# A change to a kernel

A Trainium2 kernel in Tile. Each change is traced through the code before it is run; then its result is given, and at the end why.

## The inputs

From the reference program:

~~~python
D_MODEL = 1024
BATCH = 1
SEQ = 256
DEPTH = 2
DEC_BATCH = 8
DEC_SEQ = 8
PAST_LEN = 256
PAGE_SIZE = 128
D_MIX = D_MODEL
HEAD_DIM = 64
D_ATT = (3 * D_MIX) // 8
D_REC = (3 * D_MIX) // 8
D_CONV = D_MIX - D_ATT - D_REC
N_HEADS_ATT = D_ATT // HEAD_DIM
N_HEADS_REC = D_REC // HEAD_DIM
DILATED_BRANCHES = ((128, 1), (512, 4), (2048, 16))
WIN_MAX = max(w for w, _ in DILATED_BRANCHES)
ROPE_THETA = 10000.0
CONV_WIDTH = 3
D_FF = -(-8 * D_MODEL // (3 * 256)) * 256
D_IN_PROJ = 3 * D_ATT + 4 * D_REC + 3 * D_CONV
Q_BLOCK = 128
REC_CHUNK = 64
NORM_EPS = 1e-6
kernel_name = 'hymba_dilated_hgrn2_shortconv_step'
_drawn_inputs = setup_inputs
def setup_inputs(seed: int = 0) -> dict:
    key = jax.random.key(seed)
    ks = jax.random.split(key, 20)
    wbuf = min(WIN_MAX, PAST_LEN)
    f32 = jnp.float32
    nrm = lambda k, s: jax.random.normal(k, s, f32)
    return {
        'x_prompt': nrm(ks[0], (BATCH, SEQ, D_MODEL)),
        'x_sample': nrm(ks[1], (DEC_BATCH, DEC_SEQ, D_MODEL)),
        'cache_k': nrm(ks[2], (DEPTH, DEC_BATCH, wbuf, N_HEADS_ATT, HEAD_DIM)),
        'cache_v': nrm(ks[3], (DEPTH, DEC_BATCH, wbuf, N_HEADS_ATT, HEAD_DIM)),
        'state_hgrn': 0.5 * nrm(ks[4], (DEPTH, DEC_BATCH, N_HEADS_REC, HEAD_DIM, HEAD_DIM)),
        'state_conv': nrm(ks[5], (DEPTH, DEC_BATCH, CONV_WIDTH - 1, D_CONV)),
        'c_prompt': nrm(ks[6], (BATCH, D_MODEL)),
        'c_sample': nrm(ks[7], (DEC_BATCH, D_MODEL)),
        'w_ada': 0.5 * D_MODEL ** -0.5 * nrm(ks[8], (DEPTH, D_MODEL, 6 * D_MODEL)),
        'b_ada': 0.01 * nrm(ks[9], (DEPTH, 6 * D_MODEL)),
        'w_in': D_MODEL ** -0.5 * nrm(ks[10], (DEPTH, D_MODEL, D_IN_PROJ)),
        'conv_w': CONV_WIDTH ** -0.5 * nrm(ks[11], (DEPTH, CONV_WIDTH, D_CONV)),
        'conv_b': 0.01 * nrm(ks[12], (DEPTH, D_CONV)),
        'hgrn_lb_logits': 0.5 * nrm(ks[13], (DEPTH, D_REC)),
        'hgrn_norm_w': 1.0 + 0.01 * nrm(ks[14], (DEPTH, D_REC)),
        'w_out': D_MIX ** -0.5 * nrm(ks[15], (DEPTH, D_MIX, D_MODEL)),
        'w_ffn_in': D_MODEL ** -0.5 * nrm(ks[16], (DEPTH, D_MODEL, 2 * D_FF)),
        'w_ffn_out': D_FF ** -0.5 * nrm(ks[17], (DEPTH, D_FF, D_MODEL)),
        'final_norm_w': 1.0 + 0.01 * nrm(ks[18], (D_MODEL,)),
    }
def setup_inputs(seed=0):
    import zlib
    import numpy as np
    out = dict(_drawn_inputs(seed))
    spreads = {}
    factors = {}
    for name, (base, spread) in spreads.items():
        noise = np.random.default_rng([zlib.crc32(name.encode()), seed]).standard_normal(out[name].shape)
        drawn = base * np.exp(spread * noise) if base else spread * noise
        out[name] = jnp.asarray(drawn.astype(out[name].dtype))
    for name, factor in factors.items():
        out[name] = (out[name] * factor).astype(out[name].dtype)
    return out
~~~

## The kernel

This version passes the check below. Parts that the changes do not touch are left out, as marked.

~~~python
from contextlib import ExitStack
import numpy as np
import concourse.bass as bass
import concourse.tile as tile
from concourse import mybir
from concourse._compat import with_exitstack
FT = mybir.dt.float32
FR = mybir.dt.float32r
I32 = mybir.dt.int32
AF = mybir.ActivationFunctionType
OP = mybir.AluOpType
AX = mybir.AxisListType
DEPTH, DM, SEQ, NB, DS, PAST = 2, 1024, 256, 8, 8, 256
NS = NB * DS
T = SEQ + NS
KT = DM // 128
HD = 64
DA = 384
DC = 256
NP = 3
DFF = 2816
KF = DFF // 128
DIN = 3 * DA + 4 * DA + 3 * DC
EPS = 1e-6
LEVELS = 7
RING, WSP = 7, 4
SLOT = 1024
QA, KA, VA, QR, FRG, IR, GR, BC, CC, XC = 0, 3, 6, 9, 12, 15, 18, 21, 23, 25
WIN_TILES = [t + i for t, n in ((FRG, 3), (QR, 3), (IR, 3), (KA, 3), (QA, 3), (VA, 3), (GR, 3), (CC, 2), (XC, 2), (BC, 2))
             for i in range(n)]
# ... lines 31 to 37 stand in the diff
    plan = []
    def ada(n):
        for _ in range(n):
            plan.append(next(units))
    for l in range(DEPTH):
        n = len(WIN_TILES)
        if l == 0:
            for b in range(4):
                plan += [("ada0", b, h) for h in range(4)]
                plan += [("w0", b, j) for j in range(2)]
# ... lines 48 to 54 stand in the diff
        for i in range(KT):
            plan.append(("wout", l, i))
# ... lines 57 to 66 stand in the diff
@with_exitstack
def trunk(ctx, tc, A):
    nc = tc.nc
    PS = bass.MemoryType.PSUM
    pinned = {"tensor"}
    class Engine:
        def __init__(self, name):
            self.name, self.engine = name, getattr(nc, name)
        def __getattr__(self, op):
            f = getattr(self.engine, op)
            def call(*args, **kw):
                r = f(*args, **kw)
                if self.name in pinned:
# ... lines 80 to 82 left out
    V, S, G, P, D = (Engine(n) for n in ("vector", "scalar", "gpsimd", "tensor", "sync"))
    consts = ctx.enter_context(tc.tile_pool(name="consts", bufs=1))
    ring = ctx.enter_context(tc.tile_pool(name="ring", bufs=RING))
    wsp = ctx.enter_context(tc.tile_pool(name="wsp", bufs=WSP))
    work = ctx.enter_context(tc.tile_pool(name="work", bufs=2))
    psum = ctx.enter_context(tc.tile_pool(name="psum", bufs=1, space=PS))
    def ps_mm():
        return psum.tile([128, 512], FT, name="mm", tag="mm", bufs=3)
    def ps_s(shape):
        return psum.tile(list(shape), FT, name="s", tag="s", bufs=2)
    def bank_s():
        return ps_s([128, 512])
    def ps_t(shape):
        return psum.tile(list(shape), FT, name="t", tag="t", bufs=2)
    def ps_a(shape):
        return psum.tile(list(shape), FT, name="a", tag="a", bufs=1)
    def tmp(n=T):
        t = work.tile([128, T], FT, name="tmp", tag="tmp", bufs=5)
        return t[:, :n]
    def slot(e):
        kind, l, i = e
        if kind == "wfo":
            k0, n = WFO_PARTS[i % 4]
            o = 128 * (i // 4 * KF + k0)
            return A["wfo"][l, 128 * o:128 * (o + 128 * n)].rearrange("(p n) -> p n", p=128), 128 * n
        if kind == "w0":
            j0, j1 = START[i]
# ... lines 110 to 119 stand in the diff
        i = state["split"]
        assert i < state["load"], i
        raw, n = raws.pop(i), slot(items[i])[1]
        hi = wsp.tile([128, SLOT], FR, name="whi")
        lo = wsp.tile([128, SLOT], FR, name="wlo")
        state["out"] += 1
        S.activation(hi[:, :n], raw[:, :n], AF.Copy)
        ready[i] = (hi, lo)
        state["split"] += 1
        def low():
            V.tensor_tensor(lo[:, :n], raw[:, :n], hi[:, :n], op=OP.subtract)
            state["freed"] += 1
        return low
    def pump():
# ... lines 134 to 144 stand in the diff
                state["load"] += 1
                did = True
            i = state["split"]
            if i < min(state["load"], state["hold"]):
                if items[i][0] in ("ada", "ada0"):
                    state["split"] += 1
                    did = True
                elif state["out"] < WSP:
                    split()()
                    did = True
            if not did:
                return
    def next_kind():
        return items[state["take"]][0] if state["take"] < len(items) else None
    def take_raw():
        pump()
        i = state["take"]
# ... lines 162 to 168 stand in the diff
        while next_kind() in ("ada", "ada0"):
            cluster()
        pump()
        i = state["take"]
        assert items[i][0] == kind, (items[i], kind)
        state["take"] += 1
        return ready.pop(i)
    def free(n=1):
# ... lines 177 to 206 stand in the diff
            cluster()
        flush()
    cT = consts.tile([128, KT, 32], FT, name="cT")
    x = consts.tile([128, KT, T], FT, name="x")
    C = {}
    def split_cols(t, cols):
        c = 0
        for name, n in cols:
            C[name] = t[:, c:c + n]
            c += n
    early_cols = [("ident", 128), ("fold", 36), ("fold0", 18), ("bada", DEPTH * 48), ("logits", 2 * NP)]
    early = consts.tile([128, sum(n for _, n in early_cols)], FT, name="early")
    split_cols(early, early_cols)
    ident, fold, fold0 = C["ident"], C["fold"], C["fold0"]
    bada = C["bada"].rearrange("p (l t) -> p l t", l=DEPTH)
    logits = C["logits"].rearrange("p (l c) -> p l c", l=2)
    sil = consts.tile([128, KT, 32], FT, name="sil")
    mod = [consts.tile([128, 48, 9], FT, name=f"mod{l}") for l in range(DEPTH)]
    ada_ps = {}
    def ada_step():
        e, raw = take_raw()
# ... lines 228 to 233 stand in the diff
            k = 2 * h + j % 2 if kind == "ada0" else h
            P.matmul(ps[32 * j:32 * j + 32, :], sil[:, k, :], raw[:, 256 * j:256 * j + 256],
                     start=first, stop=last, skip_group_check=True)
        free_raw(e)
        if not last:
            return None
        bank = ada_ps[0]
        def copy():
            sb = tmp(256)
            S.activation(sb, ps, AF.Copy)
            return lambda: end(sb)
        def end(sb):
            fd = fold0 if kind == "ada0" else fold
            n = fd.shape[1]
            pt = bank[:, 256:256 + 2 * n].rearrange("p (j b) -> p j b", b=9)
            for s in range(2):
                P.matmul(pt.rearrange("p (j s) b -> p s j b", s=2)[:, s], sb[:, 128 * s:128 * s + 128],
                         fd.rearrange("p (j b) -> p j b", b=9), start=True, stop=True, skip_group_check=True)
            if kind == "ada0":
                groups = [(0, 2 * u, 0, 1, 0.0), (0, 8 + 2 * u, 1, 2, 1.0)]
            else:
                l, part = ADA_UNITS[u]
                groups = [(l, 8 * part, 0, 4, 1.0 if part in (1, 4) else 0.0)]
            for l, t0, j0, j1, one in groups:
                n = 2 * (j1 - j0)
                bb = bada[:, l, t0:t0 + n, None].to_broadcast([128, n, 9])
                V.scalar_tensor_tensor(mod[l][:, t0:t0 + n, :], pt[:, 2 * j0:2 * j1], one, bb, op0=OP.add, op1=OP.add)
        return copy
    def run_ada(n=99):
        ends = []
        while n and next_kind() in ("ada", "ada0"):
            end = ada_step()
            if end:
                ends.append(end)
            n -= 1
        return ends
    ones = consts.tile([128, 128], FT, name="ones")
    V.memset(ones, 1.0)
    bones = consts.tile([128, 128], FT, name="bones")
    V.memset(bones, 0.0)
    for i in (0, 64):
        V.memset(bones[i:i + 64, i:i + 64], 1.0)
    eps = consts.tile([128, 1], FT, name="eps")
    V.memset(eps, EPS)
    junk = consts.tile([128, 1], FT, name="junk")
# ... lines 279 to 282 left out
        (whi, wlo), (xhi, xlo) = w, xs
        P.matmul(out, whi, xhi, start=start, stop=False)
        P.matmul(out, whi, xlo, start=False, stop=False)
        P.matmul(out, wlo, xhi, start=False, stop=stop)
    def mtile(kind, xs, order=None, bank=None, last=False):
        pieces = cut(take(kind), KT)
        ps = (bank or ps_mm)()
# ... lines 290 to 295 left out
    def take3(kind):
        return [cut(take(kind), KT) for _ in range(3)]
# ... lines 298 to 310 left out
    def start():
        begin()
        begin_sum()
        m = Modulation(0, begin_rb(), 0, 8)
        m.us_norm(V, 0, 2)
        def block(b, fold, low):
            fold()
            ka, kb = 2 * b, 2 * b + 1
# ... lines 319 to 327 stand in the diff
            m.us_low(ka, kb + 1)
            low()
            m.scaled(kb)
            m.high(kb)
            m.low(kb)
            split()()
            pump()
        for _ in range(3):
            ada_step()
        fold = ada_step()()
        warm(2)
        block(0, fold, split())
        banks = [ps_mm() for _ in range(3)] + [bank_s(), bank_s(), ps_t([128, 512]), ps_t([128, 512])]
        warm(5, banks[-1])
        for b in range(4):
# ... lines 343 to 345 left out
                pieces += [[(hi[:, c:c + 128], lo[:, c:c + 128]) for c in (256 * j, 256 * j + 128)]
                           for j in range(j1 - j0)]
            todo = []
            for j0, j1 in START:
                for i in range(2):
                    k = 2 * b + i
# ... lines 352 to 358 stand in the diff
                        if n == at[i]:
                            copy = ada_step()
                    if n == at[3]:
                        fold, low = copy(), split()
                    if n == at[4]:
                        block(b + 1, fold, low)
                P.matmul(banks[j][:, :T], w, a, start=k == 0 and x_part == w_part == 0, stop=k == KT - 1 and w_part == 1)
            state["out"] -= 2
            if b == 1:
                lower_bounds()
        state["hold"] = len(items)
        pump()
        return banks
    def hilo(hi, lo, src):
        S.activation(hi, src, AF.Copy)
        V.tensor_tensor(lo, src, hi, op=OP.subtract)
    sums = {}
    def add_square(k):
        if k == 0:
            sums["acc"] = work.tile([128, T], FT, name="sqacc", bufs=1)
            S.activation(sums["acc"], x[:, 0], AF.Square)
        elif k < KT - 1:
            sq = tmp()
            S.activation(sq, x[:, k], AF.Square)
            G.tensor_tensor(sums["acc"], sums["acc"], sq, op=OP.add)
        else:
            table(AF.Abs_reciprocal_sqrt, x[:, KT - 2, 0:1])
            sums["last"] = tmp()
            S.activation(sums["last"], x[:, k], AF.Square)
    def inv_rms(y, ps, width):
        S.activation(y, ps, AF.Abs_reciprocal_sqrt, bias=eps, scale=1.0 / width)
        t = tmp()
        V.scalar_tensor_tensor(t, ps, EPS * width, y, op0=OP.add, op1=OP.mult)
        V.scalar_tensor_tensor(t, t, -0.5 / width, y, op0=OP.mult, op1=OP.mult)
        V.scalar_tensor_tensor(y, t, 1.5, y, op0=OP.add, op1=OP.mult)
    def table(func, dep):
        S.activation(junk, dep, func)
    def per_seq(l, t):
        return mod[l][:, t, 1:9, None].to_broadcast([128, NB, DS])
    def seqs(ap):
        return ap.rearrange("p (b t) -> p b t", b=NB)
    hh = consts.tile([128, KT, T], FR, name="hh")
    hl = consts.tile([128, KT, T], FR, name="hl")
    h = [(hh[:, k], hl[:, k]) for k in range(KT)]
    class Modulation:
        def __init__(self, l, rb, sh, sc):
            self.l, self.rb, self.sh, self.sc, self.ts = l, rb, sh, sc, {}
        def scaled(self, k):
            self.ts[k] = tmp(SEQ)
            V.scalar_tensor_tensor(self.ts[k], x[:, k, :SEQ], mod[self.l][:, self.sc + k, 0:1], self.rb[:, :SEQ],
                                   op0=OP.mult, op1=OP.mult)
        def high(self, k):
            S.activation(hh[:, k, :SEQ], self.ts[k], AF.Identity, bias=mod[self.l][:, self.sh + k, 0:1], scale=1.0)
        def low(self, k):
            V.scalar_tensor_tensor(hl[:, k, :SEQ], self.ts[k], mod[self.l][:, self.sh + k, 0:1], hh[:, k, :SEQ],
                                   op0=OP.add, op1=OP.subtract)
        def us_seq(self, E, src, part, k0, k1, op):
            E.tensor_tensor(us_all[:, k0:k1].rearrange("p k (b t) -> p k b t", b=NB),
                            src[:, k0:k1].rearrange("p k (b t) -> p k b t", b=NB),
                            mod[self.l][:, part + k0:part + k1, 1:9, None].to_broadcast([128, k1 - k0, NB, DS]), op=op)
        def us_scale(self, E, k0, k1, first=False):
            self.us_seq(E, x[:, :, SEQ:] if first else us_all, self.sc, k0, k1, OP.mult)
        def us_shift(self, E, k0, k1):
            self.us_seq(E, us_all, self.sh, k0, k1, OP.add)
        def us_norm(self, E, k0, k1, first=True):
            E.tensor_tensor(us_all[:, k0:k1], x[:, k0:k1, SEQ:] if first else us_all[:, k0:k1],
                            self.rb[:, None, SEQ:].to_broadcast([128, k1 - k0, NS]), op=OP.mult)
        def us_high(self, k0, k1):
            S.activation(hh[:, k0:k1, SEQ:], us_all[:, k0:k1], AF.Copy)
        def us_low(self, k0, k1):
            V.tensor_tensor(hl[:, k0:k1, SEQ:], us_all[:, k0:k1], hh[:, k0:k1, SEQ:], op=OP.subtract)
    us_all = consts.tile([128, KT, NS], FT, name="us_all")
    def norm(finish, l=None, sh=None, sc=None, kind=None):
        pinned.update(("vector", "scalar"))
# ... lines 433 to 439 stand in the diff
        ps = ps_t([128, T])
        P.matmul(ps, ones, sums["acc"], start=True, stop=False)
        P.matmul(ps, ones, sums["last"], start=False, stop=True)
# ... lines 443 to 449 stand in the diff
            m.us_shift(V, 0, 2)
            m.us_high(0, 2)
            m.scaled(1)
            m.low(0)
            m.us_low(0, 2)
            m.high(1)
            m.low(1)
            m.us_norm(G, 2, KT, first=False)
            m.us_shift(G, 2, KT)
            folds = [end() for end in ends]
        free()
        pinned.difference_update(("vector", "scalar"))
        if not kind:
            return m.rb
        def before(k):
            if k > 1:
                m.scaled(k)
# ... lines 467 to 472 left out
            if k == 1:
                for done in folds:
                    done()
            if k == KT - 1:
                table(AF.Silu if kind == "wfi" else AF.Sigmoid, hl[:, k, 0:1].bitcast(FT))
        return group, before
    def residual(l, g, m, ps):
        t = work.tile([128, NS], FT, name="rt")
        V.tensor_tensor(seqs(t), seqs(ps[:, SEQ:T]), per_seq(l, g + m), op=OP.mult)
        V.scalar_tensor_tensor(x[:, m, :SEQ], ps[:, :SEQ], mod[l][:, g + m, 0:1], x[:, m, :SEQ],
                               op0=OP.mult, op1=OP.add)
        V.tensor_tensor(x[:, m, SEQ:], x[:, m, SEQ:], t, op=OP.add)
        add_square(m)
    def warm(n, bank=None):
# ... lines 487 to 494 stand in the diff
        D.dma_start(early, A["early"])
        pump()
        S.activation(sil, cT, AF.Silu)
        table(AF.Abs_reciprocal_sqrt, sil[:, 0, 0:1])
        sums["sq"] = [work.tile([128, T], FT, name="sqacc", bufs=1)] + [tmp() for _ in range(4)]
        sums["sq"] += [wsp.tile([128, SLOT], FR, name="whi")[:, :T].bitcast(FT) for _ in range(3)]
        for k, sq in enumerate(sums["sq"]):
            if k in (2, 4, 6):
                V.tensor_tensor(sq, x[:, k], x[:, k], op=OP.mult)
            else:
                S.activation(sq, x[:, k], AF.Square)
    def begin_sum():
        sums["ps"] = ps_t([128, T])
        for k, sq in enumerate(sums["sq"]):
            P.matmul(sums["ps"], ones, sq, start=k == 0, stop=k == KT - 1)
    def begin_rb():
        rb = work.tile([128, T], FT, name="rstd", bufs=1)
        inv_rms(rb, sums["ps"], DM)
        return rb
    late_cols = [("cos", T), ("sin", T), ("Bp", 384), ("Bs", PAST + 32), ("bmask", NB), ("sel", 64),
                 ("convw", DEPTH * 8), ("normw", DEPTH * NP), ("fnw", KT)]
    late = consts.tile([128, sum(n for _, n in late_cols)], FT, name="late")
    masks = consts.tile([128, LEVELS, 64], I32, name="masks")
    split_cols(late, late_cols)
    cos, sin, Bp, Bs, bmask, fnw = (C[n] for n in ("cos", "sin", "Bp", "Bs", "bmask", "fnw"))
    sel = C["sel"].rearrange("p (h c) -> p h c", h=2)
    convw = C["convw"].rearrange("p (l j i) -> p l j i", l=DEPTH, j=2)
    normw = C["normw"].rearrange("p (l c) -> p l c", l=DEPTH)
    AT = consts.tile([128, 2, 2, NP, 128], FT, name="AT")
    G.memset(AT, 0.0)
    ATs = consts.tile([128, NP, 64], FT, name="ATs")
    G.memset(ATs, 0.0)
# ... lines 527 to 549 left out
    def hgrn(l, mp, q, f, kk, iv, ivs, s0, o, active, done):
        def level(i, Qt, Kt, sample):
            E, O = ps_s([128, 2, NP, 64]), ps_s([128, 2, NP, 64])
# ... lines 553 to 583 left out
        def sample_outputs(so):
            d = ps_t([128, NP, NS])
            for p in range(NP):
                for hp in range(2):
                    P.matmul(d[heads(hp), p, :], ivs[heads(hp), p, :], ATs[heads(hp), p, :], start=p == 0, stop=False,
                             skip_group_check=True)
# ... lines 590 to 617 left out
        V.tensor_tensor(Q, q, f, op=OP.mult)
# ... lines 619 to 623 left out
        for i in range(1, 9):
# ... lines 625 to 627 left out
            elif i == 7:
                E, O = ps_s([128, 2, NP, 64]), ps_s([128, 2, NP, 64])
# ... lines 630 to 635 left out
            else:
                cross = mp.tile([128, 2, NP, 128], FT, name="cross", tag="f", bufs=1)
                E, O = ps_s([128, NP, 128]), ps_s([128, NP, 128])
# ... lines 639 to 689 left out
        def out(d, c, n):
            V.tensor_copy(o[:, :, c:c + n], d)
            S.activation(osq[:, :, c:c + n], d, AF.Square)
# ... lines 693 to 743 left out
        G.tensor_tensor(rot, rot, sin, op=OP.mult)
        V.tensor_tensor(dst, dst, rot, op=OP.add)
# ... lines 746 to 758 left out
    def attention(l, q, k, v, vs, mix, active, softmaxes_done):
        with tc.tile_pool(name=f"att{l}", bufs=2) as mp:
# ... lines 761 to 767 left out
            def scores(i):
                kind, g, p = units[i]
# ... lines 770 to 787 left out
            def flip(i):
                kind, g, p = units[i]
# ... lines 790 to 805 left out
            def values(i):
                kind, g, p = units[i]
# ... lines 808 to 830 left out
            def place(i):
                kind, g, p = units[i]
                if kind == "p":
                    return
                pt = ps_t([128, 128])
                P.transpose(pt, po[i], ident)
                hi, lo = mix[p]
                c = SEQ + 32 * g
# ... lines 839 to 848 left out
            for i in range(n + 4):
# ... lines 850 to 855 left out
                if 0 <= i - 3 < n:
                    while VA + 2 not in active:
                        yield
                    values(i - 3)
                    if i - 3 >= NP:
                        cached(Vc, "Vc", i - 1)
                if i - 4 >= 0:
                    place(i - 4)
                if i == n:
                    softmaxes_done()
# ... lines 866 to 875 stand in the diff
            gs = mp.tile([128, NP, T], FT, name="gs")
            cc = mp.tile([128, 2, T], FT, name="cc")
            v = mp.tile([128, 2, DA], FT, name="v")
            vs = mp.tile([128, DA], FT, name="vs")
            G.memset(vs[64:128], 0.0)
            o = mp.tile([128, NP, T], FT, name="o")
            hstack = ExitStack()
            hpool = hstack.enter_context(tc.tile_pool(name=f"hgrn{l}", bufs=1))
            s0 = hpool.tile([128, NP, NB, 64], FT, name="s0")
            q = hpool.tile([128, NP, T], FT, name="q", tag="Qr", bufs=2)
            f = hpool.tile([128, NP, T], FT, name="f", tag="f", bufs=1)
            kk = hpool.tile([128, NP, T], FT, name="kk", tag="Kr", bufs=2)
            iv = hpool.tile([128, 2, DA], FT, name="iv")
            ivs = hpool.tile([128, NP, 64], FT, name="ivs")
            def later(t, src, dst=None):
                first = t
                while len(first.shape) > 2:
                    first = first[:, 0]
                G.tensor_copy(first[:, 0:1], hl[:, KT - 1, 0:1].bitcast(FT))
                D.dma_start(t if dst is None else dst, src)
            def conv(j):
                w = convw[:, l, j]
                for dst, tap in ((cc[:, j, :SEQ], lambda i: up[:, j, i:i + SEQ]),
                                 (seqs(cc[:, j, SEQ:]), lambda i: us[:, j, :, i:i + DS])):
                    V.tensor_scalar(dst, tap(0), w[:, 0:1], w[:, 3:4], op0=OP.mult, op1=OP.add)
                    for i in (1, 2):
                        V.scalar_tensor_tensor(dst, tap(i), w[:, i:i + 1], dst, op0=OP.mult, op1=OP.add)
            def feature_out(t, ps):
                if FRG <= t < FRG + 3:
                    p = t - FRG
                    S.activation(f[:, p], ps[:, :T], AF.Sigmoid)
                    S.activation(kk[:, p], ps[:, :T], AF.Sigmoid, scale=-1.0)
# ... lines 908 to 914 left out
                elif GR <= t < GR + 3:
                    S.activation(gs[:, t - GR], ps[:, :T], AF.Copy)
                elif IR <= t < IR + 3:
                    token_major(t - IR, ps, iv, iv_samples, iv_done)
                elif VA <= t < VA + 3:
                    token_major(t - VA, ps, v, v_samples, v_done)
                elif CC <= t < CC + 2:
                    S.activation(cc[:, t - CC], ps[:, :T], AF.Copy)
                elif XC <= t < XC + 2:
                    j = t - XC
                    V.tensor_tensor(up[:, j, 2:], cc[:, j, :SEQ], ps[:, :SEQ], op=OP.mult)
                    V.tensor_tensor(us[:, j, :, 2:], seqs(cc[:, j, SEQ:]), seqs(ps[:, SEQ:T]), op=OP.mult)
                    conv(j)
                else:
                    j = t - BC
                    oc = tmp()
                    V.tensor_tensor(oc, cc[:, j], ps[:, :T], op=OP.mult)
                    hilo(*mix[6 + j], oc)
            def gate_rec():
                r = nc.scalar.activation(gs, gs, AF.Silu)
                tc.keep_in_program_order(r)
                for p in range(NP):
                    V.scalar_tensor_tensor(o[:, p], o[:, p], normw[:, l, p:p + 1], gs[:, p], op0=OP.mult, op1=OP.mult)
                    hilo(*mix[3 + p], o[:, p])
            def token_major(p, ps, dst, samples, done):
                a = gs[:, p]
                S.activation(a, ps[:, :T], AF.Copy)
                def turn():
                    pt = ps_t([128, 3, 128])
                    for j in range(2):
                        P.transpose(pt[:, j, :], a[:, 128 * j:128 * j + 128], ident)
                    P.transpose(pt[0:NS, 2, :], a[:, SEQ:], ident)
# ... lines 947 to 953 stand in the diff
            def v_done(p):
                if p == 2:
                    active.add(VA + 2)
                    D.dma_start(A["o_vp"][l], v)
                    D.dma_start(A["o_vs"][l], vs[:NS])
            def iv_samples(p, a):
                for hp in range(2):
                    S.activation(ivs[heads(hp), p, :], a[:, 64 * hp:64 * hp + 64], AF.Copy)
            def v_samples(p, a):
                S.activation(vs[:NS, 128 * p:128 * p + 128], a, AF.Copy)
            if l == 0:
                early_raw["ada0", 1, 0] = s0.rearrange("p a b c -> p (a b c)")[:, :SLOT]
                pinned.update(("vector", "scalar", "sync"))
                first = start()
                pinned.difference_update(("vector", "scalar", "sync"))
                later(late, A["late"])
                later(masks.bitcast(FT), A["masks"], masks)
                later(s0, A["s0"][0])
            else:
                first = mtiles(group, h, before=before)
                later(s0, A["s0"][l])
            later(c0, A["c0"][l])
            G.memset(up[:, :, 0:2], 0.0)
            G.tensor_copy(us[:, :, :, 0:2], c0)
# ... lines 978 to 980 left out
            def hgrn_done():
                hstack.close()
                active.remove("hgrn")
                every[0] = 7
            def add_hgrn():
                every[0] = 6
                count[0] = -6
                active.add("hgrn")
                sides.append(hgrn(l, hpool, q, f, kk, iv, ivs, s0, o, active, hgrn_done))
            if l == 0:
                add_hgrn()
            for t in WIN_TILES[len(first):]:
                if t == VA:
                    D.dma_start(A["o_kT"][l], kR)
                    sides.append(attention(l, qR, kR, v, vs, mix, active, gate_rec))
                feature_out(t, mtile("win", h, bank=bank_s if l and t == QR else None))
                if t == QR + 2:
                    add_hgrn()
            D.dma_start(A["o_cp"][l], up[:, :, SEQ:])
            D.dma_start(A["o_cs"][l], us[:, :, :, DS:])
# ... lines 1001 to 1006 stand in the diff
            group, before = norm(lambda: residual(l, 16, KT - 1, ps), l, 24, 32, "wfi")
        with tc.tile_pool(name=f"ffn{l}", bufs=1) as fp:
# ... lines 1009 to 1015 stand in the diff
                V.tensor_tensor(a, a, pu[:, :T], op=OP.mult)
                hilo(*act[k], a)
            pend = mtiles(group, h, before=before)
            for k in range(KF):
# ... lines 1020 to 1025 stand in the diff
                    k0, n = WFO_PARTS[part]
                    pieces = cut(take("wfo"), n)
                    for k in range(n):
                        mm3(ps[:, :T], pieces[k], act[k0 + k], k0 + k == 0, k0 + k == KF - 1)
                    if m < KT - 1 or part < 3:
# ... lines 1031 to 1049 stand in the diff
    pos = np.concatenate([np.arange(SEQ), PAST + np.tile(np.arange(DS), NB)]).astype(np.float64)
    ang = np.tile(freqs, 4)[:, None] * pos[None, :]
    c = {"cos": np.cos(ang).astype(np.float32), "sin": np.sin(ang).astype(np.float32)}
    c["ident"] = np.eye(128, dtype=np.float32)
    r, n = np.arange(128)[:, None], np.arange(36)[None, :]
    c["fold"] = ((r // 32 == n // 9) & (r % 32 == n % 9)).astype(np.float32)
    n = n[:, :18]
    c["fold0"] = ((r // 64 == n // 9) & (r % 32 == n % 9)).astype(np.float32)
    def bias(d):
        n = np.zeros(d.shape)
        for win, dil in ((128, 1), (512, 4), (2048, 16)):
            n += (d >= 0) & (d <= win) & (d % dil == 0)
        return np.where(n > 0, np.log(np.maximum(n, 1)), -1e30).astype(np.float32)
    i = np.arange(128)[:, None]
    c["Bp"] = np.concatenate([bias(i - np.arange(128)[None, :]), bias(128 + i - np.arange(256)[None, :])], axis=1)
    r, n = np.arange(128), np.arange(32)
    t, j = r % DS, r // 32
    d = np.where(n[None, :] // DS == j[:, None], t[:, None] - n[None, :] % DS, -1)
    bs = np.concatenate([bias(PAST + t[:, None] - np.arange(PAST)[None, :]), bias(d)], axis=1)
    c["Bs"] = bs
    masks = np.zeros((128, LEVELS, 64), np.int32)
    s, t = (np.arange(128) % 64)[:, None], np.arange(64)[None, :]
# ... lines 1072 to 1076 left out
    c["bmask"] = (np.arange(128)[:, None] % 64 // DS == np.arange(NB)[None, :]).astype(np.float32)
    r, c2 = np.arange(128)[:, None, None], np.arange(32)[None, None, :]
    c["sel"] = ((r // 32 == c2 // DS) & (r % 32 == DS * np.arange(2)[None, :, None] + c2 % DS)).astype(np.float32)
# ... lines 1080 to 1083 left out
def _layout(i):
# ... lines 1085 to 1089 left out
    d["cT"] = c.T.reshape(KT, 128, 32).transpose(1, 0, 2)
    wa = f["w_ada"].reshape(DEPTH, KT, 128, 6, 1024)
    d["wada"] = np.stack([wa[l, :, :, p] for l, p in ADA_UNITS])
    a = wa[0, :, :, :2].reshape(4, 2, 128, 2, 4, 256)
    d["wada0"] = a.transpose(4, 0, 2, 3, 1, 5).reshape(4, 4, 128, SLOT)
# ... lines 1095 to 1097 left out
    d["early"] = np.concatenate([d.pop(n).reshape(128, -1) for n in names], axis=1)
    w = f["w_in"].reshape(DEPTH, KT, 128, DIN // 128, 128)
    w0 = w[0][:, :, WIN_TILES[:NSTART]].reshape(4, 2, 128, NSTART, 128).transpose(0, 2, 3, 1, 4).reshape(4, 128, -1)
    d["w0"] = np.zeros((4, 2, 128, SLOT), np.float32)
    for j, (j0, j1) in enumerate(START):
        d["w0"][:, j, :, :256 * (j1 - j0)] = w0[:, :, 256 * j0:256 * j1]
    d["win"] = w[:, :, :, WIN_TILES].transpose(0, 3, 2, 1, 4).reshape(DEPTH, len(WIN_TILES), 128, SLOT)
    d["wout"] = f["w_out"].reshape(DEPTH, KT, 128, KT, 128).transpose(0, 3, 2, 1, 4).reshape(DEPTH, KT, 128, SLOT)
    d["wfi"] = (f["w_ffn_in"].reshape(DEPTH, KT, 128, 2, KF, 128).transpose(0, 4, 3, 2, 1, 5)
                .reshape(DEPTH, 2 * KF, 128, SLOT))
    w = f["w_ffn_out"].reshape(DEPTH, KF, 128, KT, 128)
    d["wfo"] = np.concatenate([w[:, k0:k0 + n, :, m].transpose(0, 2, 1, 3).reshape(DEPTH, -1)
                               for m in range(KT) for k0, n in WFO_PARTS], axis=1)
    ck = f["cache_k"].reshape(DEPTH, 2, 4, PAST, NP, 128)
    d["ck"] = ck.transpose(0, 1, 4, 5, 2, 3)
    cv = f["cache_v"].reshape(DEPTH, 2, 4, 2, 128, NP, 128)
    d["cv"] = cv.transpose(0, 1, 5, 4, 2, 3, 6).reshape(DEPTH, 2, NP, 128, 4, 256)
    a = f["state_hgrn"].reshape(DEPTH, NB, NP, 2, HD, HD).transpose(0, 3, 4, 2, 1, 5)
    d["s0"] = a.reshape(DEPTH, 128, NP, NB, HD)
    d["c0"] = f["state_conv"].reshape(DEPTH, NB, 2, 2, 128).transpose(0, 4, 3, 1, 2)
    cw = np.concatenate([f["conv_w"], f["conv_b"][:, None]], axis=1)
    d["convw"] = cw.reshape(DEPTH, 4, 2, 128).transpose(3, 0, 2, 1)
    d["normw"] = _feat(f["hgrn_norm_w"], NP)
    d["fnw"] = _feat(f["final_norm_w"], KT)
# ... lines 1122 to 1128 stand in the diff
    import concourse.bacc as bacc
    from concourse.bass_utils import run_bass_kernel_spmd
    arrays = _layout(inputs)
    nc = bacc.Bacc("TRN2", target_bir_lowering=False, num_devices=1)
    A = {n: nc.dram_tensor(n, a.shape, mybir.dt.from_np(a.dtype), kind="ExternalInput").ap() for n, a in arrays.items()}
    for n, s in _OUTS.items():
        A[n] = nc.dram_tensor(n, s, FT, kind="ExternalOutput").ap()
# ... lines 1136 to 1142 stand in the diff
    hp = r["o_hp"].transpose(0, 2, 1, 3).reshape(DEPTH, 1, 6, HD, HD)
    hs = r["o_hs"].transpose(0, 3, 2, 1, 4).reshape(DEPTH, NB, 6, HD, HD)
    cp = r["o_cp"].transpose(0, 3, 2, 1).reshape(DEPTH, 1, 2, DC)
    cs = r["o_cs"].transpose(0, 3, 4, 2, 1).reshape(DEPTH, NB, 2, DC)
    c = np.ascontiguousarray
    return (c(y[:SEQ].reshape(1, SEQ, DM)), c(y[SEQ:].reshape(NB, DS, DM)),
            c(k[:, :SEQ].reshape(DEPTH, 1, SEQ, 6, HD)), c(vp), c(hp), c(cp),
            c(k[:, SEQ:].reshape(DEPTH, NB, DS, 6, HD)), c(vs), c(hs), c(cs))
~~~

## The check

Each version is built for the chip and then run in the instruction-level simulator with its race detector on. The run must end, and the outputs must be finite and agree with the reference within bounds. A version can fail by a data race, a semaphore race, a deadlock, NaN or inf, wrong values, a read of memory that it has not written, or a refusal by the build. The simulator fills memory that was never written with NaN and refuses most reads of bytes that still belong to an earlier tile. Tile gives a tile its slot at its first write; tiles of one tag take their slots in the order in which the code first writes them, while other ready work may be reordered; a deadlock over slots is found when the kernel is built. The race detector takes semaphore waits and drains, with what follows from them, as order. Queue order serves between TensorE's matmuls and transposes, except in the row-tile case below; on another engine it does not order a compute instruction's write after an earlier compute instruction's read, whatever the distance. It also counts as data races, when nothing orders them, two engines on one PSUM bank and 32-partition quadrant, reads included; two matmuls from different row tiles of one tiling mode into one bank and quadrant; and two Pool instructions in which different Q7 cores both read or both write the same 16 partitions, the cores being counted from each operand's start partition. A wait on an engine's compute instruction covers its earlier compute instructions. Most reads of SBUF or PSUM bytes last written under another tensor's name are refused, padding included.

## Change 1, to the kernel above

~~~diff
--- before.py
+++ after.py
@@ -31,7 +31,7 @@
 WFO_PARTS = ((0, 6), (6, 5), (11, 6), (17, 5))
 START = ((0, 4), (4, 7))
 NSTART = 7
-FILL = (2, 6)
+FILL = {("wfi", 0): (2, 12), ("win", 1): (2, 12), ("wfi", 1): (2, 6)}
 ADA_UNITS = [(0, 2), (0, 4), (0, 3), (0, 5), (1, 1), (1, 0), (1, 2), (1, 4), (1, 3), (1, 5)]
 def _plan():
     units = iter([("ada", u, h) for u in range(len(ADA_UNITS)) for h in range(KT)])
@@ -48,7 +48,7 @@
             steps = {i: 2 for i in range(n - 20, n, 2)}
             ada(2)
         else:
-            steps = {2: sum(FILL), **{i: 2 for i in range(5, 21, 2)}}
+            steps = {2: sum(FILL["win", l]), **{i: 2 for i in range(5, 15, 2)}}
         for i in range(NSTART if l == 0 else 0, n):
             plan.append(("win", l, i))
             ada(steps.get(i, 0))
@@ -57,10 +57,9 @@
             ada({3: 2}.get(i, 0) if l == 0 else 0)
         for i in range(2 * KF):
             plan.append(("wfi", l, i))
-            ada(sum(FILL) if i == 2 else {8: 4, 24: 4, 40: 2}.get(i, 0) if l == 0 else 0)
+            ada(sum(FILL["wfi", l]) if i == 2 else {8: 4, 24: 4, 40: 2}.get(i, 0) if l == 0 else 0)
         for i in range(4 * KT):
             plan.append(("wfo", l, i))
-            ada({8: 4, 20: 2}.get(i, 0) if l == 0 else 0)
     rest = list(units)
     assert not rest, len(rest)
     return plan
@@ -110,10 +109,9 @@
             return A["w0"][l, i][:, :256 * (j1 - j0)], 256 * (j1 - j0)
         return A[{"ada": "wada", "ada0": "wada0"}.get(kind, kind)][l, i], SLOT
     items = _plan()
+    spared = set()
     state = {"hold": 0, "load": 0, "split": 0, "take": 0, "freed": 0, "out": 0}
-    raws, ready, early_raw = {}, {}, {}
-    mh = consts.tile([128, KT, T], FR, name="mh")
-    ml = consts.tile([128, KT, T], FR, name="ml")
+    raws, ready, early_raw, spare = {}, {}, {}, []
     def split():
         while items[state["split"]][0] in ("ada", "ada0"):
             state["split"] += 1
@@ -134,11 +132,16 @@
         while True:
             did = False
             i = state["load"]
-            if i < len(items) and (i - state["freed"] < RING or items[i] in early_raw):
+            if i < len(items) and (i - state["freed"] < RING or items[i] in early_raw
+                                    or items[i][0] == "ada" and spare):
                 src, n = slot(items[i])
                 if items[i] in early_raw:
                     state["freed"] += 1
                     raws[i] = early_raw.pop(items[i])
+                elif items[i][0] == "ada" and spare:
+                    spared.add(items[i])
+                    state["freed"] += 1
+                    raws[i] = spare.pop()
                 else:
                     raws[i] = ring.tile([128, SLOT], FT, name="raw")
                 D.dma_start(raws[i][:, :n], src)
@@ -162,7 +165,7 @@
         state["take"] += 1
         return items[i], raws.pop(i)
     def free_raw(e):
-        if e != ("ada0", 1, 0):
+        if e != ("ada0", 1, 0) and e not in spared:
             state["freed"] += 1
         pump()
     def take(kind):
@@ -177,30 +180,32 @@
         state["out"] -= n
         pump()
     sides, off, every, count, done = [], [], [6], [0], [0]
-    def put_off(f):
-        off.append((done[0], f))
-    def flush(wait=0):
-        while off and done[0] - off[0][0] >= wait:
-            off.pop(0)[1]()
+    def put_off(f, wait):
+        off.append((done[0] + wait, f))
+    def flush(all=True):
+        due = [e for e in off if all or e[0] <= done[0]]
+        for e in due:
+            off.remove(e)
+            e[1]()
     def cluster():
         side = count[0] >= 3
         if side:
             count[0] = 0
-        flush(3)
+        flush(False)
         if sides and side:
             try:
                 next(sides[0])
             except StopIteration:
                 sides.pop(0)
         for end in run_ada(4):
-            put_off(end())
+            put_off(end(), 6)
     def step(n=1):
         count[0] += n
         done[0] += n
         if sides and count[0] >= every[0]:
             cluster()
         elif not sides:
-            flush(3)
+            flush(False)
     def finish_sides():
         while sides:
             count[0] = 3
@@ -228,6 +233,7 @@
         kind, u, h = e
         first, last = h == 0, h == (3 if kind == "ada0" else KT - 1)
         if first:
+            flush()
             ada_ps[0] = ps_a([128, 512])
         ps = ada_ps[0][:, :256]
         for j in range(4):
@@ -319,9 +325,9 @@
             E = V if b == 0 else G
             if b == 0:
                 m.us_norm(G, 2, KT)
+            m.scaled(ka)
             m.us_scale(E, ka, kb + 1)
             m.us_shift(E, ka, kb + 1)
-            m.scaled(ka)
             m.high(ka)
             m.us_high(ka, kb + 1)
             m.low(ka)
@@ -352,7 +358,7 @@
                     for x_part, w_part in ((0, 0), (1, 0), (0, 1)):
                         todo += [(j, k, pieces[j][i][w_part], h[k][x_part], x_part, w_part) for j in range(j0, j1)]
             if b < 3:
-                at = (2, 4, 12, 12, 20) if b else (8, 14, 18, 22, 30)
+                at = (4, 4, 20, 20, 30) if b else (8, 8, 22, 22, 32)
             for n, (j, k, w, a, x_part, w_part) in enumerate(todo):
                 if b < 3:
                     for i in range(4):
@@ -433,7 +439,7 @@
         flush()
         group = take3(kind) if kind else None
         finish()
-        ends = run_ada(FILL[0])
+        ends = run_ada(FILL[kind, l][0])
         m = Modulation(l, None, sh, sc)
         if kind:
             m.us_scale(G, 0, KT, first=True)
@@ -443,7 +449,7 @@
         m.rb = work.tile([128, T], FT, name="rstd", bufs=1)
         inv_rms(m.rb, ps, DM)
         if kind:
-            ends += run_ada(FILL[1])
+            ends += run_ada(FILL[kind, l][1])
             m.us_norm(V, 0, 2, first=False)
             m.scaled(0)
             m.high(0)
@@ -487,8 +493,43 @@
         ps = bank if bank is not None else ps_t([128, 128])
         for _ in range(n):
             P.matmul(ps[:, :128], ones, ones, start=True, stop=True, skip_group_check=True)
+    def last_tile(l, m, ps):
+        pinned.update(("vector", "scalar", "sync"))
+        parts = ((0, SEQ), (SEQ, T))
+        sq, t = tmp(), work.tile([128, NS], FT, name="rt")
+        rb = work.tile([128, T], FT, name="rstd", bufs=1)
+        sum_ps = ps_t([128, T])
+        P.matmul(sum_ps, ones, sums["acc"], start=True, stop=False, skip_group_check=True)
+        table(AF.Abs_reciprocal_sqrt, x[:, m - 1, 0:1])
+        V.scalar_tensor_tensor(x[:, m, :SEQ], ps[:, :SEQ], mod[l][:, 40 + m, 0:1], x[:, m, :SEQ],
+                               op0=OP.mult, op1=OP.add)
+        V.tensor_tensor(seqs(t), seqs(ps[:, SEQ:T]), per_seq(l, 40 + m), op=OP.mult)
+        V.tensor_tensor(x[:, m, SEQ:], x[:, m, SEQ:], t, op=OP.add)
+        for a, b in parts:
+            S.activation(sq[:, a:b], x[:, m, a:b], AF.Square)
+            P.matmul(sum_ps[:, a:b], ones, sq[:, a:b], start=False, stop=True, skip_group_check=True)
+        for a, b in parts:
+            S.activation(rb[:, a:b], sum_ps[:, a:b], AF.Abs_reciprocal_sqrt, bias=eps, scale=1.0 / DM)
+        S.activation(x[:, m], x[:, m], AF.Copy, scale=fnw[:, m:m + 1])
+        def newton(a, b):
+            n = tmp()[:, a:b]
+            V.scalar_tensor_tensor(n, sum_ps[:, a:b], EPS * DM, rb[:, a:b], op0=OP.add, op1=OP.mult)
+            V.scalar_tensor_tensor(n, n, -0.5 / DM, rb[:, a:b], op0=OP.mult, op1=OP.mult)
+            V.scalar_tensor_tensor(rb[:, a:b], n, 1.5, rb[:, a:b], op0=OP.add, op1=OP.mult)
+        def out(E, name, y, k0, k1, a, b):
+            V.tensor_tensor(y[:, k0:k1], x[:, k0:k1, a:b], rb[:, None, a:b].to_broadcast([128, k1 - k0, b - a]),
+                            op=OP.mult)
+            E.dma_start(A[name][:, k0:k1], y[:, k0:k1])
+        newton(0, SEQ)
+        out(D, "o_yp", x[:, :, :SEQ], 0, 2, 0, SEQ)
+        out(S, "o_yp", x[:, :, :SEQ], 2, 4, 0, SEQ)
+        newton(SEQ, T)
+        out(D, "o_ys", us_all, 0, KT, SEQ, T)
+        out(S, "o_yp", x[:, :, :SEQ], 4, 6, 0, SEQ)
+        out(D, "o_yp", x[:, :, :SEQ], 6, KT, 0, SEQ)
+        pinned.difference_update(("vector", "scalar", "sync"))
     def begin():
-        warm(9)
+        warm(11)
         D.dma_start(cT, A["cT"])
         for i in (0, 4):
             D.dma_start(x[:, i:i + 4], A["xT"][:, i:i + 4])
@@ -866,10 +907,13 @@
                 yield
     active = set()
     for l in range(DEPTH):
-        with tc.tile_pool(name=f"mix{l}", bufs=1) as mp:
+        with ExitStack() as mstack:
+            mp = mstack.enter_context(tc.tile_pool(name=f"mix{l}", bufs=1))
             up = mp.tile([128, 2, SEQ + 2], FT, name="up")
             us = mp.tile([128, 2, NB, DS + 2], FT, name="us")
             c0 = mp.tile([128, 2, NB, 2], FT, name="c0")
+            mh = mp.tile([128, KT, T], FR, name="mh")
+            ml = mp.tile([128, KT, T], FR, name="ml")
             mix = [(mh[:, k], ml[:, k]) for k in range(KT)]
             qR = mp.tile([128, NP, T], FT, name="qR")
             kR = mp.tile([128, NP, T], FT, name="kR")
@@ -947,7 +991,7 @@
                     S.activation(dst[:, :, 128 * p:128 * p + 128], pt[:, 0:2], AF.Copy)
                     samples(p, pt[0:NS, 2, :])
                     done(p)
-                put_off(turn)
+                put_off(turn, 8)
             def iv_done(p):
                 if p == 2:
                     active.add(IR + 2)
@@ -1001,6 +1045,8 @@
             order = [6, 7, 3, 4, 5, 0, 1, 2]
             for m, ps in enumerate(mtiles(take3("wout"), mix, order, before=lambda k: finish_sides() if k == 0 else None)):
                 residual(l, 16, m, ps)
+            xp = mstack.enter_context(tc.tile_pool(name=f"spare{l}", bufs=1))
+            spare.extend(xp.tile([128, SLOT], FT, name=f"raw{i}") for i in range(6 if l == 0 else 2))
             for m in range(3, KT - 1):
                 residual(l, 16, m, mtile("wout", mix, order))
             ps = mtile("wout", mix, order, last=True)
@@ -1009,7 +1055,6 @@
             ah = fp.tile([128, KF, T], FR, name="ah")
             al = fp.tile([128, KF, T], FR, name="al")
             act = [(ah[:, k], al[:, k]) for k in range(KF)]
-            ys = fp.tile([128, 3, T], FT, name="ys")
             def gated(k, pg, pu):
                 a = tmp()
                 S.activation(a, pg[:, :T], AF.Silu)
@@ -1020,6 +1065,8 @@
                 while len(pend) < 2:
                     pend.append(mtile("wfi", h, bank=bank_s if k == 1 else None))
                 gated(k, pend.pop(0), pend.pop(0))
+            if l < DEPTH - 1:
+                spare.extend(fp.tile([128, SLOT], FT, name=f"raw{i}") for i in range(5))
             for m in range(KT):
                 ps = ps_mm()
                 for part in range(4):
@@ -1031,19 +1078,12 @@
                         free()
                 if m < KT - 1:
                     residual(l, 40, m, ps)
-                    if l == DEPTH - 1 and m >= 4:
-                        S.activation(ys[:, m - 4], x[:, m], AF.Copy, scale=fnw[:, m:m + 1])
+                    if l == DEPTH - 1:
+                        S.activation(x[:, m], x[:, m], AF.Copy, scale=fnw[:, m:m + 1])
                 elif l < DEPTH - 1:
                     group, before = norm(lambda: residual(l, 40, m, ps), l + 1, 0, 8, "win")
                 else:
-                    rb = norm(lambda: residual(l, 40, m, ps))
-                    for k in (0, 1, 2, 3, 7):
-                        y = tmp()
-                        V.scalar_tensor_tensor(y, x[:, k], fnw[:, k:k + 1], rb, op0=OP.mult, op1=OP.mult)
-                        if k == 0:
-                            G.tensor_tensor(ys, ys, rb[:, None, :].to_broadcast([128, 3, T]), op=OP.mult)
-                        D.dma_start(A["o_y"][:, k], y)
-                    D.dma_start(A["o_y"][:, 4:7], ys)
+                    last_tile(l, m, ps)
 def _constants():
     half = HD // 2
     freqs = (10000.0 ** (-np.arange(half, dtype=np.float64) / half))
@@ -1122,7 +1162,7 @@
     names = ("cos", "sin", "Bp", "Bs", "bmask", "sel", "convw", "normw", "fnw")
     d["late"] = np.concatenate([d.pop(n).reshape(128, -1) for n in names], axis=1)
     return {k: np.ascontiguousarray(v) for k, v in d.items()}
-_OUTS = {"o_y": (128, KT, T), "o_kT": (DEPTH, 128, NP, T), "o_vp": (DEPTH, 128, 2, DA), "o_vs": (DEPTH, 64, DA),
+_OUTS = {"o_yp": (128, KT, SEQ), "o_ys": (128, KT, NS), "o_kT": (DEPTH, 128, NP, T), "o_vp": (DEPTH, 128, 2, DA), "o_vs": (DEPTH, 64, DA),
          "o_hp": (DEPTH, 128, NP, HD), "o_hs": (DEPTH, 128, NP, NB, HD), "o_cp": (DEPTH, 128, 2, 2),
          "o_cs": (DEPTH, 128, 2, NB, 2)}
 def kernel(**inputs):
@@ -1136,7 +1176,7 @@
     with tile.TileContext(nc, schedule_with_timeline_sim=True) as tc:
         trunk(tc, A)
     r = run_bass_kernel_spmd(nc, [arrays], core_ids=[0]).results[0]
-    y = r["o_y"].transpose(1, 0, 2).reshape(DM, T).T
+    y = np.concatenate([r["o_yp"], r["o_ys"]], axis=2).transpose(1, 0, 2).reshape(DM, T).T
     k = r["o_kT"].transpose(0, 3, 2, 1).reshape(DEPTH, T, 6, HD)
     vp = r["o_vp"].transpose(0, 2, 1, 3).reshape(DEPTH, 1, SEQ, 6, HD)
     vs = r["o_vs"].reshape(DEPTH, NB, DS, 6, HD)
~~~

### Trace

1. Hunks in order.
- `FILL` becomes a dict per norm. The `_plan` ada counts move, and the ada items inside `wfo` go.
- `slot` area: `spared` and `spare` are added, and `mh`/`ml` leave `consts`.
- `pump`: an `ada` item may load into a popped spare tile; `free_raw` skips spared items.
- `put_off`/`flush`: each entry has its own due count, and `flush(all=True)` runs everything.
- `ada_step`: `flush()` before `ps_a` (PSUM tag "a", `bufs=1`).
- `block`: `scaled(ka)` moves up; the `at` positions change.
- `norm`: `run_ada` takes `FILL[kind, l]`.
- `last_tile` is new: PSUM tag "t", work tags "tmp", "rt", "rstd", outputs `o_yp` and `o_ys`. `warm(11)` replaces 9.
- mix pool: an `ExitStack`; `mh`, `ml` now in it; spare pool `xp` of 6 or 2 tiles.
- `turn` is put off by 8. ffn: `ys` goes, 5 spares come. The host concatenates the two outputs.

2. Do the ada units still add up, so that `assert not rest` holds? `ADA_UNITS` has 10 entries and `KT` is 8, so 80 items. Layer 0: 2, then 10 steps of 2 (i = 7, 9, ..., 25) = 20, then 2 in wout, which gives 24. wfi 0: 14 + 4 + 4 + 2 = 24, total 48. win 1: 14 + 5·2 = 24, total 72. wfi 1: 8, total 80. The assert passes, and these counts leave no room for unseen ada calls.

3. Are the modulation parts ready when used? Norm "wfi" of layer 0 needs parts 3 and 4 of layer 0: units 1 and 2, items 8 to 23, all before item 24. Norm "win" of layer 1 needs units 4 and 5, items 32 to 47, all before item 48. The `flush()` at the top of `norm` would run any of their put-off folds still left. Readiness holds by plan position.

4. Can a spare outlive its pool? Layer 0 adds 6 spares after three wout items. At most `WSP` = 4 splits run ahead and the ring holds 7, so nearly all of the 14 ada items at `i == 2` are still unloaded, and at least 6 take spares. All 14 are consumed by the two `run_ada` calls in `norm`, inside `mstack`. Layer 1 adds 2 against 8 ada items, about 3 of which could have been loaded ahead, so 5 remain. In the ffn, 5 spares meet the 14 ada of win 1, with 32 `wfo` items between. In each case `load` and `freed` rise together for a spared item, so `i - state["freed"]` still counts ring tiles only. No spare survives its pool.

5. Ada group boundaries against PSUM tag "a". The tile is made by
`return psum.tile(list(shape), FT, name="a", tag="a", bufs=1)`,
one slot. A unit writes it with 8 `ada_step` calls. At h = 7 the step returns `copy`, whose call issues `S.activation(sb, ps, AF.Copy)` and returns `end`. `end` then issues matmuls into `bank[:, 256:...]` and a vector read of `pt`. So unit u's tile has accesses until both closures have run.

Question: does any new batch length run past a unit's last step before those closures run? `run_ada` only collects:
`end = ada_step()` / `if end: ends.append(end)`.

6. Old value by hand: norm "wfi" of layer 0 starts at item 24 = unit 3, h = 0. `run_ada(2)` takes 24 and 25, `run_ada(6)` takes 26 to 31. The batch ends exactly at h = 7, so no new "a" tile starts before `end()` runs.

New value: `("wfi", 0): (2, 12)`. `run_ada(2)` takes 24, 25. `run_ada(12)` takes 26 to 37.
- Trip 1: item 26, unit 3, h = 2.
- Trip 6: item 31, unit 3, h = 7, `last`; `copy` is appended, not called.
- Trip 7: item 32, unit 4, h = 0, `first`. `flush()` runs, then `ada_ps[0] = ps_a([128, 512])` and four matmuls into it.
- Trip 12: item 37, unit 4, h = 5.

7. Does the added `flush()` close this? It empties `off`, which is filled only by `put_off`. `norm` flushed at its top, and unit 3's closure sits in the local list `ends`, never in `off`. The copy is issued only at `folds = [end() for end in ends]`, after `m.us_shift(G, 2, KT)`, and the folding matmuls only in `before` at `if k == 1: for done in folds: done()`. The flush does not reach it.

8. Consequence. Unit 4's first matmul must wait for the only "a" slot, since a tile takes its slot at its first write and the slot returns when all accessors of the earlier tile are done. Unit 3's accessors include the fold matmuls in `end`. These come later in code order on TensorE, and `pinned = {"tensor"}` keeps TensorE in program order. The unit 4 matmul waits for the fold matmuls, and the fold matmuls queue behind it. Neither can go. The scheduler cannot reorder a pinned engine, so this cycle exists on every schedule.

9. Other places with the same shape. After item 37 the next group is `8: 4` in wfi, items 38 to 41. If `cluster` takes it as one `run_ada(4)`, it finishes unit 4 at item 39 and starts unit 5 at 40 before `put_off(end(), 6)` calls the copy. Norm "win" of layer 1 starts at 48 and takes 14, items 48 to 61, crossing unit 6 to 7 at item 56. Norm "wfi" of layer 1 starts at 72 and takes 8, exactly unit 9, so it is clean. The first cycle is met first.

10. `last_tile`, briefly. `sum_ps` starts with one full-width `start=True` matmul; the two later matmuls use `start=False` on columns whose written bits are set, so they add, as the Trainium skill's PSUM page describes. `ps` is tag "mm" and `sum_ps` tag "t", so they are separate tiles. `x[:, m]` is scaled by `fnw` after the squares that read it, in pinned scalar order and with tracked dependencies. `us_all` is [128, 8, 64], matching `o_ys`. `o_yp` is written in k ranges 0–2, 2–4, 4–6, 6–8, complete. The DMAs go out on sync and scalar queues and touch no PSUM. Nothing fails here.

11. The `block` reorder moves `scaled(ka)` ahead of the sample ops; it reads `x`, `mod` and `rb`, all written earlier. The `at` tuple for b = 0 begins (8, 8, 22, 22): the inner loop over four entries runs a step for each match, so `copy` is set at the fourth before `n == at[3]` uses it. For b ≥ 1, (4, 4, 20, 20) behaves the same. The mix pool gains the 20480 bytes that `consts` loses. No space sum is needed there.

12. Weighing. Accounting, spare lifetimes and `last_tile` close. The one-slot PSUM tag "a" does not: the 12-long `run_ada` in `norm` opens unit 4's tile while unit 3's copy and folds are still uncalled, and the pinned tensor order makes the wait circular. The forecast is a slot deadlock, found when the kernel is built, before any value is computed.

Verdict before the run: it deadlocks (chance of passing: 5 in 100).

### Result

The version deadlocked.

~~~text
DeadlockException: Deadlock detected!
Tile a_2851 (needed by I-2852, InstMatmult from kernel.py::77) is waiting for a slot of tag 'a' (without tag= or offset=, a tile's tag is its name) of pool 'psum' (bufs=1); all of that tag's slots are held by a_2804.
Tile raw_2862 (needed by I-2863, InstDMACopy from kernel.py::77) is waiting for a slot of tag 'raw' (without tag= or offset=, a tile's tag is its name) of pool 'ring' (bufs=7); all of that tag's slots are held by raw_2645, raw_2651, raw_2687, raw_2725, raw_2763, raw_2809, raw_2856.
Tile whi_3022 (needed by I-3024, InstActivation from kernel.py::77) is waiting for a slot of tag 'whi' (without tag= or offset=, a tile's tag is its name) of pool 'wsp' (bufs=4); all of that tag's slots are held by whi_2683, whi_2721, whi_2759, whi_2904.
If the tiles on a line above must be live at the same time, raise bufs= for their tag or give some of them another tag.
  line 1176, in kernel: with tile.TileContext(nc, schedule_with_timeline_sim=True) as tc:
~~~

## Trying a fix

Steps 6 to 8 found this. Tile a_2851 is unit 4's and a_2804, holding the `bufs=1` slot, is unit 3's; the seven `raw` and four `whi` holders are likely stuck behind it. Closing inside `run_ada` also covers step 9's items 39/40 and 55/56.

~~~diff
--- before.py
+++ after.py
@@ -269,4 +269,6 @@
         ends = []
         while n and next_kind() in ("ada", "ada0"):
+            if ends and items[state["take"]][2] == 0:
+                ends.pop()()()
             end = ada_step()
             if end:
~~~

Every access of the finished unit's tile now precedes the next unit's first matmul in code, so the slot comes free under pinned order. The crossings all lie inside one `run_ada` call, and each early fold takes one `tmp` that its own matmuls release at once. The longer fills, the two-part `last_tile` and the spare tiles have not yet been simulated. A second fault there, or in left-out lines that the longer delays touch, is the main risk. Chance of passing: 77 in 100.

The patched version passed the check.

The run confirms that closing a unit inside `run_ada` removes the deadlock and that the longer fills, `last_tile` and the spare tiles pass together; it was not run on a chip. No hunk is proven alone. The patch cures the fault and keeps the `(2, 12)` fills. It gives up an overlap: at a crossing, the fold matmuls directly follow the copy and wait for it, instead of being put off. The tries' guess at the `raw` and `whi` holders stays untested.

## Why change 1 failed

A tile of a one-slot tag gives the slot back only after its last accessor, so no accessor may stand in pinned TensorE order behind the next tile's first write. The slot count comes from `ps_a`; the release is how Tile works. That a_2804 is unit 3's is likely, since ids do not name units. The earlier `FILL = (2, 6)` ended each norm's batch at h = 7, before any new bank.

On a chip. The build stops while the instructions are being ordered, so no program exists and nothing reaches a chip.

The trace in hindsight. Steps 5 to 8 decided it, by the right cause, and they hold.

Step 8's TensorE order rests partly on the left-out body of `Engine`. Step 4's "about 3 of which could have been loaded ahead" is an estimate that the runs do not settle.

Step 9's other crossings were not reached in the failing run. In the patched version the plan still has them, at items 40 and 56, but `run_ada` issues the pending copy and folds before either item opens its unit's tile. The pass agrees with step 10's reading of `last_tile`.

To carry over. When a batch length over a one-slot PSUM tag grows, count whether the batch opens the next tile before the closures that finish the previous one have been called, and check whether a flush reaches the list that holds them.
